# A change to a kernel

A Trainium2 kernel in raw Bass. Each change is traced through the code before it is run; then its result is given, and at the end why.

## The inputs

From the reference program:

~~~python
D_MODEL = 1024
BATCH = 1
SEQ = 1024
DEPTH = 1
CTX_LEN = 256
GRID_W = 64
D_MIX = D_MODEL
D_GMLP = D_MIX // 2
G_A = 4
GA_DIM = D_GMLP // G_A
CHUNK_A = 2 * GRID_W
D_MLSTM = D_MIX - D_GMLP
H_B = 4
HV = D_MLSTM // H_B
HK = HV // 2
D_QK = H_B * HK
CONV_W = 3
CHUNK_B = 128
N_GATES = 4 * H_B
D_IN = 2 * D_GMLP + 2 * D_QK + 2 * D_MLSTM + N_GATES
D_FF = 4 * D_MODEL
ALPHA = (2 * DEPTH) ** 0.25
BETA = (8 * DEPTH) ** -0.25
LN_EPS = 1e-5
_first_inputs = first_inputs
_narrow_inputs = first_inputs
DEPTH_2 = 2
HEAD_DIM = 64
ROT_DIM = HEAD_DIM // 4
ROPE_THETA = 500000.0
BLOCK = 128
NORM_EPS = 1e-6
RWKV_HEADS = 6
RWKV_WIDTH = RWKV_HEADS * HEAD_DIM
DECAY_RANK = 64
ICL_RANK = 64
GN_EPS = 64e-5
DECAY_SCALE = math.exp(-0.5)
DSA_HEADS = 4
DSA_WIDTH = DSA_HEADS * HEAD_DIM
IDX_HEADS = 8
IDX_DIM = 32
IDX_ROT_DIM = IDX_DIM // 4
DSA_TOPK = 256
DIL_WINDOWS = (128, 512, 2048)
DIL_RATES = (1, 4, 16)
DIL_GROUPS = 3
DIL_HEADS_PER_GROUP = 2
PLE_DIM = 256
def setup_inputs(seed=0):
    out = dict(first_inputs(seed))
    for name, value in second_inputs(seed + 1).items():
        if name != "x":
            out[name + "_2"] = value
    return out
def setup_inputs(seed=0):
    import zlib
    import numpy as np
    out = dict(_drawn_inputs(seed))
    spreads = {}
    factors = {'norm_g_2': 8.0,
     'rwkv_w_up_2': 200.0,
     'rwkv_a0_2': 8.0,
     'rwkv_a_up_2': 4.734,
     'rwkv_k_k_2': 200.0,
     'rwkv_k_a_2': 8.0,
     'rwkv_r_k_2': 5.496,
     'rwkv_ln_g_2': 200.0,
     'rwkv_ln_b_2': 200.0,
     'ple_norm_g_2': 200.0,
     'p_2': 57.995,
     'rwkv_w0_2': 39.774,
     'ple_w_gate_2': 64.0,
     'ple_w_proj_2': 58.278}
    for name, (base, spread) in spreads.items():
        noise = np.random.default_rng([zlib.crc32(name.encode()), seed]).standard_normal(out[name].shape)
        drawn = base * np.exp(spread * noise) if base else spread * noise
        out[name] = __import__('jax').numpy.asarray(drawn.astype(out[name].dtype))
    for name, factor in factors.items():
        out[name] = (out[name] * factor).astype(out[name].dtype)
    return out
~~~

## The kernel

This version passes the check below. Parts that the changes do not touch are left out, as marked.

~~~python
# ... lines 1 to 6 stand in the diff
U8 = mybir.dt.uint8
ALU = mybir.AluOpType
ACT = mybir.ActivationFunctionType
X = mybir.AxisListType.X
P = 128
D = 1024
KC = D // P
SEQ = 1024
CTX = 256
NT = SEQ // P
NTC = CTX // P
DMA = 16
COL = 512
D_IN = 2576
H_B, HK, HV = 4, 64, 128
G_A, GA = 4, 128
D_FF = 4096
ALPHA = 2.0 ** 0.25
LN_EPS = 1e-5
VA = HV + 1
BIG = 1e30
ROW_CTX = 1
ROW_LAT = CTX + 3
ROWS_Z1 = CTX + SEQ + 4
START = 80
# ... lines 32 to 57 left out
class Steps:
# ... lines 59 to 66 left out
    def end(self):
        assert self.k == self.n, f"{self.k} steps in a trip, not {self.n}"
# ... lines 69 to 72 left out
def bc_last(ap, n):
    return ap.unsqueeze(2).to_broadcast([ap.shape[0], ap.shape[1], n])
def bc_mid(ap, n):
    return ap.unsqueeze(1).to_broadcast([ap.shape[0], n, ap.shape[1]])
def ada_phase(nc, A, S):
    W = 6 * D
    NCH = W // COL
    with Phase(nc, "ada") as ph:
# ... lines 81 to 85 left out
        acc = ph.ps("acc", [2, 2, COL])
# ... lines 87 to 90 left out
        stored = ph.sem("stored")
        w_v = A["w_ada"][0].rearrange("(k p) n -> p k n", p=P)
        with ph.block() as block:
# ... lines 94 to 111 left out
            def _(pe):
                pe.wait_ge(cond_silu, START + 1)
                with pe.Fori(0, NCH // 2) as i:
                    for j in range(2):
                        pe.wait_ge(w_in[j], START + DMA * i + DMA)
                        pe.wait_ge(summed[j], START + i)
                        for k in range(KC):
                            mm = pe.matmul(acc[:, j, :], scond[:, k, :], w[:, j, k, :], start=k == 0, stop=k == KC - 1)
                        mm.then_inc(w_used[j], 1)
            @block.vector
            def _(dve):
                dve.wait_ge(cond_in, START + 3 * DMA)
                with dve.Fori(0, NCH // 2) as i:
                    for j in range(2):
                        dve.wait_ge(w_used[j], START + i + 1)
                        cols = bass.ds((2 * i + j) * COL, COL)
                        dve.tensor_tensor(mod[:, cols], acc[:, j, :], bias[:, cols], ALU.add).then_inc(summed[j], 1)
# ... lines 129 to 140 left out
        const_in, x_in = ph.sem("const_in"), [ph.sem(f"x_in{k}") for k in range(4)]
# ... lines 142 to 144 left out
        stored = [ph.sem(f"stored{k}") for k in range(4)]
# ... lines 146 to 234 left out
def product(nc, name, hT, nt, tok0, w, kc, chunks, looped):
    with Phase(nc, name) as ph:
        wt = ph.sb("wt", [P, 2, kc, COL])
        ot = ph.sb("ot", [P, 2, nt, COL])
        acc = ph.ps("acc", [P, 8, COL])
# ... lines 240 to 243 left out
        stored = [ph.sem("stored0"), ph.sem("stored1")]
        w_v = w.rearrange("(k p) n -> p k n", p=P)
        half = (nt + 1) // 2
        bank = lambda j, t: (t if nt == 8 else j * nt + t)
        pairs = looped[0] if looped else 0
        tail = [(pairs + n // 2, n % 2) + c for n, c in enumerate(chunks)]
        def steps(eng, body):
# ... lines 251 to 259 left out
        with ph.block() as block:
            @block.sync
            def _(sp):
# ... lines 263 to 265 left out
                steps(sp, load)
            @block.tensor
            def _(pe):
                def body(trip, j, c, width, view):
                    pe.wait_ge(w_in[j], START + DMA * trip + DMA)
                    for t in range(nt):
# ... lines 272 to 276 left out
                        for k in range(kc):
                            mm = pe.matmul(acc[:, bank(j, t), 0:width], hT[:, k, (tok0 + t) * P:(tok0 + t + 1) * P],
                                           wt[:, j, k, 0:width], start=k == 0, stop=k == kc - 1)
                        mm.then_inc(made[j], 1)
                steps(pe, body)
            def copy_tiles(eng, copy, first, out_sem, trip, j, width):
                eng.wait_ge(stored[j], START + DMA * trip)
                for t in range(first, nt, 2):
                    eng.wait_ge(made[j], START + trip * nt + t + 1)
                    copy(ot[:, j, t, 0:width], acc[:, bank(j, t), 0:width]).then_inc(out_sem[j], 1)
            @block.vector
            def _(dve):
                def body(trip, j, c, width, view):
                    copy_tiles(dve, dve.tensor_copy, 0, out_v, trip, j, width)
                steps(dve, body)
            @block.scalar
            def _(act):
# ... lines 294 to 298 left out
                steps(act, body)
# ... lines 300 to 304 left out
def mlstm_prep(nc, A, S, name, nt, row0, chunk0):
    z = S["z1"]
    NJ = 2 * H_B
    with Phase(nc, name) as ph:
# ... lines 309 to 326 left out
        pT = ph.ps("pT", [P, 4, P])
# ... lines 328 to 330 left out
        const_in, in_ = ph.sem("const_in"), [ph.sem("in0"), ph.sem("in1")]
        step = ph.sem("step")
        conv, silu, qk_turned, qkT_ready = ph.sem("conv"), ph.sem("silu"), ph.sem("qk_turned"), ph.sem("qkT_ready")
        gated, absd, expd, logd = ph.sem("gated"), ph.sem("absd"), ph.sem("expd"), ph.sem("logd")
# ... lines 335 to 338 left out
        stored, ones_set = ph.sem("stored"), ph.sem("ones_set")
        N_IN, N_OUT, DVE_STEPS = 5, 4, 26
        with ph.block() as block:
# ... lines 342 to 360 left out
            def _(dve):
                dve.memset(va[:, :, :, HV:VA], 1.0).then_inc(ones_set, 1)
                dve.wait_ge(const_in, START + 10 * DMA)
                with dve.Fori(0, nt // 2) as i:
                    for j in range(2):
# ... lines 366 to 383 left out
                        dve.tensor_tensor(diag[:, :, :], bc_mid(ident[:, :], NJ), bc_last(a[:, :], P), ALU.mult).then_inc(diag_a, 1)
# ... lines 385 to 390 left out
                        dve.tensor_tensor(diag[:, :, :], bc_mid(ident[:, :], NJ), bc_last(sc[:, 1, :], P), ALU.mult).then_inc(diag_g, 1)
# ... lines 392 to 400 left out
                        for d in range(2):
                            for b, sT in enumerate((pT[:, 0:2, :], pa[:, 2, 0:2 * P].rearrange("p (m t) -> p m t", m=2))):
# ... lines 403 to 406 left out
                        for d in range(2):
                            s(dve.tensor_tensor(kw[:, 4 * d:4 * d + 4, :], kh, bc_last(ea[:, 4 * d:4 * d + 4], HK), ALU.mult))
# ... lines 409 to 416 left out
            def _(act):
                with act.Fori(0, nt // 2) as i:
                    for j in range(2):
                        n = 2 * i + j
                        act.wait_ge(gated, START + n + 1)
                        act.activation(lg[:, :], lg[:, :], ACT.Exp, scale=-1.0).then_inc(expd, 1)
                        act.wait_ge(expd, START + n + 1)
# ... lines 424 to 428 left out
                        act.activation(qkT[:, 0:2, :], pT[:, 0:2, :], ACT.Copy, scale=float(HK) ** -0.5)
                        act.activation(qkT[:, 2:4, :], pT[:, 2:4, :], ACT.Copy).then_inc(qkT_ready, 1)
# ... lines 431 to 449 left out
            def _(pe):
                pe.wait_ge(const_in, START + 10 * DMA)
                pe.wait_ge(ones_set, START + 1)
                with pe.Fori(0, nt // 2) as i:
                    for j in range(2):
# ... lines 455 to 461 left out
                        for q in range(4):
                            mm = pe.transpose(pT[:, q, :], qk[:, q * P:(q + 1) * P], ident[:, :])
# ... lines 464 to 474 left out
                        for h in range(H_B):
                            b = 64 * (h % 2)
                            out = pa[:, 2, (h // 2) * P:(h // 2 + 1) * P] if b else pT[:, h // 2, :]
# ... lines 478 to 489 left out
def mlstm_chain(nc, A, S, w_out, w_loaded):
    NJ = 2 * H_B
    with Phase(nc, "chain") as ph:
# ... lines 493 to 511 left out
        stored = [ph.sem("stored0"), ph.sem("stored1")]
# ... lines 513 to 519 left out
        with ph.block() as block:
# ... lines 521 to 532 left out
            def _(dve):
# ... lines 534 to 536 left out
                def output(s, i, k, j):
                    dve.wait_ge(inter_made, START + k + 1)
                    for d in range(2):
                        for b in range(2):
                            hs = slice(4 * d + b, 4 * d + 4, 2)
                            s(dve.tensor_tensor(t[:, hs, :], inter[:, 2 * b + d, 0:2 * VA].rearrange("p (m v) -> p m v", m=2),
                                                bc_last(e[:, 1, hs], VA), ALU.mult))
                    s(dve.tensor_tensor(num[:, j, :, :], num[:, j, :, :], bc_last(e[:, 0, :], VA), ALU.mult))
# ... lines 545 to 549 left out
                    s(dve.tensor_tensor(h[:, j, :, :], t[:, :, 0:HV], bc_last(den[:, :], HV), ALU.mult))
# ... lines 551 to 561 left out
                def state(s, k, j):
# ... lines 563 to 565 left out
                    s(dve.tensor_tensor(own[:, j, :, :], own[:, j, :, :], bc_last(wh[:, 1, :], VA), ALU.mult))
                    s(dve.tensor_tensor(C[:, :, :], C[:, :, :], bc_last(wh[:, 0, :], VA), ALU.mult))
# ... lines 568 to 618 left out
def mid(nc, A, S, ph, w_out, w_loaded, hT):
# ... lines 620 to 634 left out
    const_in, z_in, h_in, x_in = ph.sem("const_in"), *([ph.sem(f"{n}{j}") for j in range(k)] for n, k in (("z_in", 3), ("h_in", 2), ("x_in", 3)))
    stored = [ph.sem(f"stored{j}") for j in range(3)]
# ... lines 637 to 651 left out
    with ph.block() as block:
# ... lines 653 to 711 left out
        def _(dve):
# ... lines 713 to 742 left out
            def rows_out(n):
                j = n % 2
                dve.wait_ge(hs_scaled, START + n + 1)
                dve.wait_ge(o_ready, START + 2 * n + 2)
                if n >= 2:
                    dve.wait_ge(turned, START + turn_index(1, n - 2) + 1)
                dve.tensor_tensor(y[:, j, 512:1024], hh[:, j, 0, :], o[:, j, :], ALU.mult)
                dve.wait_ge(mixed_ready, START + n + 1)
                for q in range(4):
                    ins = dve.scalar_tensor_tensor(y[:, j, group(q)], mixed[:, group(q)], bs[:, q:q + 1], uv[:, n % 3, 0, group(q)], ALU.add, ALU.mult)
                ins.then_inc(y_ready, 1)
# ... lines 754 to 823 left out
        def _(act):
# ... lines 825 to 830 left out
            def groups(n):
# ... lines 832 to 950 left out
        const_in, w_in, x_in, stored = ph.sem("const_in"), *([ph.sem(f"{n}{j}") for j in range(k)] for n, k in (("w_in", 3), ("x_in", 2), ("stored", 2)))
# ... lines 952 to 960 left out
        bank = lambda n: (4, 0, 0, 4)[n // 2] + 2 * (n % 2)
# ... lines 962 to 1272 left out
        zeroed, stored = ph.sem("zeroed"), ph.sem("stored")
# ... lines 1274 to 1303 left out
HD = 64
# ... lines 1305 to 1314 left out
DSA_H = 4
IDX_H, IDX_D = 8, 32
TOPK = 256
# ... lines 1318 to 1321 left out
def rwkv(nc, A, S, l, hT):
    NG = 3
    LV = 5
    with Phase(nc, "rwkv") as ph:
# ... lines 1326 to 1349 left out
        first_in, const_in, in_ = ph.sem("first_in"), ph.sem("const_in"), [ph.sem(f"in{b}") for b in range(4)]
        step = ph.sem("step")
        names = ("wd_turned wdT_ready lowrank pre sig cums cums_out ex_ready fn_ready f_ready x4_ready "
                 "r6_ready ext_ready turned xT_ready scores masked TT_first T_turned LT_ready p_made p_out t_made t_out "
                 "dv_made dv_ready uw_made uw_ready half_made last_made tr_ready r2_ready S_made S_ready y_read zeroed").split()
        (wd_turned, wdT_ready, lowrank, pre, sig, cums, cums_out, ex_ready, fn_ready, f_ready, x4_ready,
         r6_ready, ext_ready, turned, xT_ready, scores, masked, TT_first, T_turned, LT_ready, p_made, p_out, t_made, t_out,
         dv_made, dv_ready, uw_made, uw_ready, half_made, last_made, tr_ready, r2_ready, S_made, S_ready, y_read, zeroed) = (ph.sem(n) for n in names)
        stored = [ph.sem(f"stored{b}") for b in range(4)]
# ... lines 1359 to 1362 left out
        col = lambda h: slice(h * HD, (h + 1) * HD)
# ... lines 1364 to 1366 left out
        with ph.block() as block:
# ... lines 1368 to 1389 left out
            def _(gp):
                def lower(n):
                    for g in range(NG):
                        hs = slice(2 * g, 2 * g + 2)
                        gp.wait_ge(masked, START + n * RWH + 2 * g + 2)
# ... lines 1395 to 1401 left out
                def ends(m):
# ... lines 1403 to 1410 left out
                    gp.tensor_tensor(wv[:, c, :, HD:P], heads(kk[:, m % 4, :]), heads(f[:, 3, :]), ALU.mult)
# ... lines 1412 to 1419 left out
            def _(dve):
# ... lines 1421 to 1474 left out
                def mask(n, h):
# ... lines 1476 to 1478 left out
                    dve.tensor_tensor(mT[:, n % 2, h, :, :], pairs(bk[:, (3, 0, 1, 2, 3, 0)[h], :]), masks[:, :, :], ALU.mult).then_inc(masked, 1)
                def first_pairs(n, g):
                    TT = Tb[:, n % 2, g, 1, :, :]
                    dve.wait_ge(masked, START + n * RWH + 2 * g + 2)
# ... lines 1483 to 1494 left out
                def take_S(n, c):
                    pr, po = half(c)
                    dve.wait_ge(S_made, START + 2 * n + c + 1)
                    dve.tensor_copy(St[po, :], bk[po, 6, 0:RW]).then_inc(S_ready, 1)
# ... lines 1499 to 1505 left out
                def side(n):
                    ahead, behind = n + 1 < NT, n >= 1
                    yield from keys(n + 1) if ahead else range(6)
                    yield from take_tr(n - 1) if behind else range(1)
                    yield from exponents(n + 1) if ahead else range(4)
                    yield from take_S(n - 1, 0) if behind else range(1)
                    yield
                    yield from take_S(n - 1, 1) if behind else range(1)
                    if ahead:
                        yield from scaled(n + 1)
                    if behind:
                        yield from take_y(n - 1)
# ... lines 1518 to 1528 left out
                for n in range(NT + 1):
                    if n < NT:
                        mask(n, 0)
                        mask(n, 1)
# ... lines 1533 to 1535 left out
                    if n < NT:
                        mask(n, 2)
                        mask(n, 3)
                        first_pairs(n, 1)
                        mask(n, 4)
                        mask(n, 5)
                        first_pairs(n, 2)
                    if n <= NT:
                        rest = side(n)
                        if n < NT:
                            for k in range(K):
                                take_P(n, k)
                                next(rest, None)
                                if k % 3 == 2:
                                    next(rest, None)
# ... lines 1551 to 1553 left out
            def _(act):
# ... lines 1555 to 1580 left out
                def take_dv(n):
                    act.wait_ge(dv_made, START + n + 1)
                    act.wait_ge(ext_ready, START + n + 1)
                    act.activation(wv[:, n % 3, :, 0:HD], heads(bk[:, 4, 0:RW]), ACT.Copy).then_inc(dv_ready, 1)
# ... lines 1585 to 1601 left out
                def side(n):
                    yield from take_r2(n - 1) if n >= 1 else range(1)
# ... lines 1604 to 1606 left out
                    if n + 1 < NT:
                        yield from exps(n + 1)
# ... lines 1609 to 1621 left out
                for n in range(NT + 1):
# ... lines 1623 to 1635 left out
                    if n <= NT:
                        rest = side(n)
                        if n < NT:
                            for g in range(NG):
                                take_first(n, g)
                            for k in range(K):
                                take_T(n, k)
                                if k >= 4:
                                    next(rest, None)
# ... lines 1645 to 1647 left out
            def _(pe):
# ... lines 1649 to 1672 left out
                def score(n, h):
# ... lines 1674 to 1677 left out
                    else:
                        pe.wait_ge(masked, START + RWH * n + h - 3)
# ... lines 1680 to 1682 left out
                def turn_first(n, g):
                    pe.wait_ge(TT_first, START + NG * n + g + 1)
                    pe.wait_ge(masked, START + RWH * n + 3 + g)
# ... lines 1686 to 1688 left out
                def make_P(n, k):
# ... lines 1690 to 1692 left out
                    if k == 0:
                        pe.wait_ge(masked, START + RWH * (n + 1))
# ... lines 1695 to 1725 left out
                def outputs(n):
# ... lines 1727 to 1732 left out
                    for h in range(RWH):
                        pe.matmul(bk[:, 7, col(h)], mT[:, n % 2, h, 1, :], uw[:, h, 0:HD], start=h == 0, stop=False, skip_group_check=True)
                        pe.matmul(bk[:, 7, col(h)], mT[:, n % 2, h, 3, :], v[:, h, :], start=False, stop=False, skip_group_check=True)
                def chunk(n, c, hs):
                    pr, po = half(c)
# ... lines 1738 to 1740 left out
                    for h in hs:
                        at = col(h)
                        W = uw[pr, h, HD:P]
# ... lines 1744 to 1746 left out
                        pe.matmul(bk[po, 6, at], be[pr, n % 3, at], uw[pr, h, 0:HD], start=h == 0, stop=False, skip_group_check=True)
                        mm = pe.matmul(bk[po, 6, at], ke[pr, n % 3, at], v[pr, h, :], start=False, stop=False, skip_group_check=True)
                    if hs[-1] == RWH - 1:
                        mm.then_inc(last_made if c else half_made, 1)
                def carry(n, c):
                    pr, po = half(c)
# ... lines 1753 to 1759 left out
                    for h in range(RWH):
                        mm = pe.matmul(bk[po, 6, col(h)], tr[pr, col(h)], St[pr, col(h)], start=False, stop=h == RWH - 1, skip_group_check=True)
# ... lines 1762 to 1782 left out
                for n in range(NT + 1):
                    ahead, behind = n + 1 < NT, n >= 1
                    if n < NT:
                        turns(n)
                    if ahead:
# ... lines 1788 to 1793 left out
                    if ahead:
# ... lines 1795 to 1803 left out
                    if ahead:
                        sums(n + 1)
                    rest = tail(n - 1) if behind else iter(())
                    if n < NT:
# ... lines 1808 to 1810 left out
                        for k in range(K):
                            if k + 1 < K:
                                make_P(n, k + 1)
                            next(rest, None)
# ... lines 1815 to 1824 left out
def dsa_prep(nc, A, S, B):
    with Phase(nc, "dprep") as ph:
# ... lines 1827 to 1829 left out
        kd, ikd = ph.sb("kd", [P, 2, HD]), ph.sb("ikd", [P, 4, IDX_D])
        tmp = ph.sb("tmp", [P, 4, 9 * 8])
        pT = ph.ps("pT", [P, 2, 8, P])
        const_in, in_, step = ph.sem("const_in"), [ph.sem("in0"), ph.sem("in1")], ph.sem("step")
        roped, turned, placed = ph.sem("roped"), ph.sem("turned"), ph.sem("placed")
        STEPS = 15
        with ph.block() as block:
# ... lines 1837 to 1845 left out
            def _(dve):
                dve.wait_ge(const_in, START + 2 * DMA)
                with dve.Fori(0, NT // 2) as i:
                    for j in range(2):
# ... lines 1850 to 1852 left out
                        for c0, nh, w, half, f0 in ((0, 5, HD, 8, 0), (384, 9, IDX_D, 4, 8)):
# ... lines 1854 to 1860 left out
                        s(dve.tensor_scalar(B["iw"][:, bass.ds(n, 1), :], z[:, j, 672:680].unsqueeze(1), float(IDX_H) ** -0.5, None, ALU.mult))
# ... lines 1862 to 1864 left out
            def _(pe):
                pe.wait_ge(const_in, START + 2 * DMA)
                with pe.Fori(0, NT // 2) as i:
                    for j in range(2):
# ... lines 1869 to 1872 left out
                        for q, x in enumerate(src):
                            mm = pe.transpose(pT[:, j, q, :], x, ident[:, :])
                        mm.then_inc(turned, 1)
            @block.scalar
            def _(act):
                with act.Fori(0, NT // 2) as i:
                    for j in range(2):
                        n = 2 * i + j
                        act.wait_ge(in_[j], START + (i + 1) * DMA)
                        act.activation(B["v"][:, bass.ds(n, 1), :], z[:, j, 320:384].unsqueeze(1), ACT.Copy)
                        act.activation(B["g"][:, bass.ds(n, 1), :], z[:, j, 680:936].unsqueeze(1), ACT.Silu)
                        act.wait_ge(turned, START + n + 1)
                        at = bass.ds(n * P, P)
                        act.activation(B["qT"][:, :, at], pT[:, j, 0:2, :], ACT.Copy)
                        act.activation(B["kT"][:, at], pT[:, j, 2, :], ACT.Copy)
                        act.activation(B["iqT"][:, :, at], pT[:, j, 3:5, :], ACT.Copy)
                        act.activation(B["ikT"][:, at], pT[:, j, 5, :], ACT.Copy).then_inc(placed, 1)
T0 = TOPK // P
NS = NT - T0
BISECT = 32
def dsa_scores(nc, A, S, B, sc):
    with Phase(nc, "dsc") as ph:
        causal = ph.sb("causal", [P, P])
        rl = ph.sb("rl", [P, 2, SEQ])
        acc = ph.ps("acc", [P, 4, 2, COL])
        const_in, made, relu, summed, step = (ph.sem(n) for n in ("const_in", "made", "relu", "summed", "step"))
        with ph.block() as block:
# ... lines 1900 to 1903 left out
            def _(pe):
                m = 0
                for t in range(T0, NT):
                    L = (t + 1) * P
                    for h in range(IDX_H):
# ... lines 1909 to 1912 left out
                        for c in range(0, L, COL):
                            w = min(COL, L - c)
                            mm = pe.matmul(acc[:, r, c // COL, 0:w], B["iqT"][pr, h // 4, t * P:(t + 1) * P], B["ikT"][pr, c:c + w],
# ... lines 1916 to 1919 left out
            def _(act):
                m = 0
                for t in range(T0, NT):
                    L = (t + 1) * P
                    for h in range(IDX_H):
# ... lines 1925 to 1927 left out
                        act.activation(rl[:, m % 2, 0:L], acc[:, h % 4, :, :].rearrange("p a n -> p (a n)")[:, 0:L], ACT.Relu,
# ... lines 1929 to 1931 left out
            def _(dve):
                dve.wait_ge(const_in, START + DMA)
                m, st = 0, 0
                for t in range(T0, NT):
                    L = (t + 1) * P
                    x, q = sc[t - T0], t - T0
                    for h in range(IDX_H):
                        dve.wait_ge(relu, START + m + 1)
                        iw = B["iw"][:, t, h:h + 1]
                        if h == 0:
                            dve.tensor_scalar(x[:, :], rl[:, m % 2, 0:L], iw, None, ALU.mult).then_inc(summed, 1)
                        else:
                            dve.wait_ge(summed, START + m)
                            dve.scalar_tensor_tensor(x[:, :], rl[:, m % 2, 0:L], iw, x[:, :], ALU.mult, ALU.add).then_inc(summed, 1)
                        m += 1
                    dve.wait_ge(summed, START + m)
                    dve.tensor_reduce(B["lo"][:, q:q + 1], x[:, :], X, ALU.min).then_inc(step, 1)
                    dve.tensor_reduce(B["hi"][:, q:q + 1], x[:, :], X, ALU.max).then_inc(step, 1)
                    st += 2
                    dve.wait_ge(step, START + st)
                    dve.tensor_tensor(x[:, t * P:L], x[:, t * P:L], causal[:, :], ALU.add).then_inc(step, 1)
                    st += 1
                dve.wait_ge(step, START + st)
def dsa_search(ph, B, sc):
# ... lines 1956 to 1959 left out
    lo, hi = B["lo"], B["hi"]
    PRE, PER = 8, 6 + NS
    def search(dve):
        s = Steps(dve, step, 0, PRE)
        s(dve.tensor_tensor(w[:, :], hi[:, :], lo[:, :], ALU.subtract))
        s(dve.scalar_tensor_tensor(cnt[:, :], lo[:, :], -1.0, lo[:, :], ALU.mult, ALU.max))
        s(dve.tensor_scalar(cnt[:, :], cnt[:, :], 1e-6, 1e-35, ALU.mult, ALU.add))
        s(dve.tensor_tensor(w[:, :], w[:, :], cnt[:, :], ALU.add))
        s(dve.tensor_tensor(lo[:, :], lo[:, :], w[:, :], ALU.subtract))
        s(dve.tensor_tensor(mid[:, :], lo[:, :], hi[:, :], ALU.add))
        s(dve.tensor_scalar(mid[:, :], mid[:, :], 0.5, None, ALU.mult))
        s(dve.memset(cnt[:, :], 0.0))
        s.end()
        with dve.Fori(0, BISECT) as i:
            s = Steps(dve, step, 0, PER)
            s.base = PRE + i * PER
            for q in range(NS):
                L = (q + T0 + 1) * P
                s(dve.tensor_scalar(junk[:, q % 2, 0:L], sc[q][:, :], mid[:, q:q + 1], 0.0, ALU.is_gt, ALU.add, accum_out=cnt[:, q:q + 1]))
            s(dve.tensor_scalar(ge[:, :], cnt[:, :], float(TOPK), None, ALU.is_ge))
            s(dve.tensor_scalar(lt[:, :], cnt[:, :], float(TOPK), None, ALU.is_lt))
            s.settle(passed)
            s(dve.copy_predicated(lo[:, :], ge[:, :], mid[:, :]))
            s.settle(passed)
            s(dve.copy_predicated(hi[:, :], lt[:, :], mid[:, :]))
            s(dve.tensor_tensor(mid[:, :], lo[:, :], hi[:, :], ALU.add))
# ... lines 1986 to 1993 stand in the diff
        ones = ph.sb("ones", [P, SEQ])
        gt, cand, pre = ph.sb("gt", [P, 2, SEQ]), ph.sb("cand", [P, SEQ]), ph.sb("pre", [P, 2, SEQ])
        mask = ph.sb("mask", [P, 2, SEQ])
        need = ph.sb("need", [P, 1])
        att = ph.sb("att", [P, 3, SEQ])
        nm, l = ph.sb("nm", [P, NM]), ph.sb("l", [P, NM])
        pT = ph.sb("pT", [P, 2, 4, P])
        o = ph.sb("o", [P, 2, DSA_H, HD])
        acc = ph.ps("acc", [P, 2, 2, COL])
        tp = ph.ps("tp", [P, 2, 4, P])
        po = ph.ps("po", [P, 2, 512])
        const_in, ones_set, step, gstep, made, masked, expd, turned, pT_ready, o_made, inv_ready, o_read, row_done, chosen, mask_ready = (
            ph.sem(n) for n in ("const_in ones_set step gstep made masked expd turned pT_ready o_made inv_ready o_read row_done chosen "
                                "mask_ready").split())
# ... lines 2008 to 2014 stand in the diff
        with ph.block() as block:
            @block.sync
# ... lines 2017 to 2032 stand in the diff
                        pe.wait_ge(masked, START + m - 1)
                    for c in range(0, L, COL):
                        w = min(COL, L - c)
                        mm = pe.matmul(acc[:, m % 2, c // COL, 0:w], B["qT"][pr, h // 2, t * P:(t + 1) * P], B["kT"][pr, c:c + w], start=True, stop=True)
                    mm.then_inc(made, 1)
                def turn(k):
                    m, b0, nb = groups[k]
                    pe.wait_ge(expd, START + m + 1)
                    if k >= 2:
                        pe.wait_ge(pT_ready, START + k - 1)
                    for b in range(nb):
                        mm = pe.transpose(tp[:, k % 2, b, :], att[:, m % 3, (b0 + b) * P:(b0 + b + 1) * P], ident[:, :])
# ... lines 2045 to 2064 stand in the diff
                            values(k - 1)
                        k += 1
                values(k - 1)
            @block.gpsimd
            def _(gp):
                count = [0]
                def s(ins):
                    count[0] += 1
                    ins.then_inc(gstep, 1)
# ... lines 2074 to 2090 stand in the diff
            def _(dve):
                count = [0]
                def s(ins):
# ... lines 2094 to 2105 stand in the diff
                    s(dve.scalar_tensor_tensor(cand[:, 0:L], x[:, :], lo, g, ALU.is_gt, ALU.subtract))
                    yield
# ... lines 2108 to 2151 stand in the diff
                def take(k):
                    nb = groups[k][2]
                    act.wait_ge(turned, START + k + 1)
                    act.activation(pT[:, k % 2, 0:nb, :], tp[:, k % 2, 0:nb, :], ACT.Copy).then_inc(pT_ready, 1)
                exps(0)
                k = 0
                for m in range(NM):
                    if m + 1 < NM:
                        exps(m + 1)
                    while k < len(groups) and groups[k][0] == m:
                        take(k)
                        k += 1
def dil_views(rows, gi):
    if RATES[gi] == 1:
        return [(slice(0, P), slice(0, NT), rows.rearrange("(n p) c -> p n c", p=P))]
    if RATES[gi] == 4:
        v = rows.rearrange("(b j r) c -> b j r c", r=4, j=P)
        return [(slice(0, P), slice(b, NT, 2), v[b]) for b in range(2)]
    v = rows.rearrange("(j n m) c -> m j n c", n=NT, m=2)
    return [(slice(64 * m, 64 * m + 64), slice(0, NT), v[m]) for m in range(2)]
def tail_weights(ph):
    return {"out": ph.sb("w_out", [P, KC, D]), "gate": ph.sb("w_gate", [P, KC, D]), "proj": ph.sb("w_proj", [P, 2, D]),
            "pT": ph.sb("pT", [P, 2, SEQ]), "loaded": [ph.sem("w_loaded0"), ph.sem("w_loaded1")]}
def dilated(nc, A, S, l, W):
    NG = 3
    with Phase(nc, "dil") as ph:
# ... lines 2178 to 2180 left out
        z = ph.sb("z", [P, NG, NT, 6, HD])
        tmp = ph.sb("tmp", [P, 2, 4, NT, 4, 8])
        qk = ph.sb("qk", [P, 2, 2, NT, P])
        att = ph.sb("att", [P, 4, 2, 2 * P])
        pT = ph.sb("pT", [P, 2, 4, P])
# ... lines 2186 to 2189 left out
        po = ph.ps("po", [P, 512])
        const_in, rope_step, gstep, turned_qk, qk_ready = (ph.sem(n) for n in "const_in rope_step gstep turned_qk qk_ready".split())
        roped = [ph.sem(f"roped{gi}") for gi in range(NG)]
        made, masked, expd, turned_p, pT_ready, o_made, o_out, stored = (
            ph.sem(n) for n in "made masked expd turned_p pT_ready o_made o_out stored".split())
# ... lines 2195 to 2198 left out
        n_in = lambda gi: len(dil_views(S["y2"], gi))
# ... lines 2200 to 2212 left out
        with ph.block() as block:
            @block.sync
            def _(sp):
# ... lines 2216 to 2228 left out
                for k, (dst, src) in enumerate(((W["out"], A["w_out_2"][l]), (W["gate"], A["ple_w_gate_2"][l]))):
# ... lines 2230 to 2232 left out
                sp.dma_start(W["pT"][:, :, :], A["pT_2"][l].rearrange("(k p) t -> p k t", p=P)).then_inc(W["loaded"][1], DMA)
# ... lines 2234 to 2249 left out
            def _(dve):
                def take_scores(m):
# ... lines 2252 to 2257 left out
                    for h in range(2):
                        ins = dve.tensor_tensor_reduce(att[:, a, h, 0:w], pa[:, m % 2, h, 0:w], mk, -float(HD) ** -0.5, BIG, ALU.add, ALU.min,
                                                       o[:, gi, n, P + h:P + h + 1])
                    ins.then_inc(masked, 1)
                def take_o(m):
                    gi, n = divmod(m, NT)
                    dve.wait_ge(o_made, START + m + 1)
                    dve.wait_ge(expd, START + m + 1)
                    dve.tensor_copy(o[:, gi, n, 0:P], po[:, 0:P]).then_inc(o_out, 1)
# ... lines 2267 to 2276 left out
            def _(act):
# ... lines 2278 to 2283 left out
                def exps(m):
                    gi, n = divmod(m, NT)
                    w = wide(m)
                    act.wait_ge(masked, START + m + 1)
                    for h in range(2):
                        ins = act.activation(att[:, m % 4, h, 0:w], att[:, m % 4, h, 0:w], ACT.Exp, scale=-1.0, bias=o[:, gi, n, P + h:P + h + 1],
                                             accum_out=o[:, gi, n, P + 2 + h:P + 3 + h])
                    ins.then_inc(expd, 1)
                def take_pT(m):
                    k = wide(m) // P
                    act.wait_ge(turned_p, START + m + 1)
                    if m >= 2:
                        act.wait_ge(o_made, START + m - 1)
                    act.activation(pT[:, m % 2, 0:2 * k, :], pt[:, m % 2, 0:2 * k, :], ACT.Copy).then_inc(pT_ready, 1)
# ... lines 2298 to 2307 left out
            def _(pe):
# ... lines 2309 to 2317 left out
                def scores(m):
                    gi, n = divmod(m, NT)
                    pe.wait_ge(qk_ready, START + m // 2 + 1)
                    if m >= 2:
                        pe.wait_ge(masked, START + m - 1)
# ... lines 2323 to 2328 left out
                def turn_p(m):
                    k = wide(m) // P
                    pe.wait_ge(expd, START + m + 1)
                    if m >= 2:
                        pe.wait_ge(pT_ready, START + m - 1)
                    for h in range(2):
                        for b in range(k):
                            mm = pe.transpose(pt[:, m % 2, k * h + b, :], att[:, m % 4, h, b * P:(b + 1) * P], ident[:, :])
                    mm.then_inc(turned_p, 1)
                def values(m):
# ... lines 2339 to 2344 left out
                    for h in range(2):
                        for b in range(k):
                            mm = pe.matmul(po[:, h * HD:(h + 1) * HD], pT[:, m % 2, k * h + b, :], z[:, gi, n + 1 - k + b, 4 + h, :],
                                           start=b == 0, stop=b == k - 1)
                    mm.then_inc(o_made, 1)
# ... lines 2350 to 2363 left out
def tail(nc, A, S, l, ph, W, hT, out):
# ... lines 2365 to 2384 left out
    const_in, ml_in = ph.sem("const_in"), ph.sem("ml_in")
    y_in, x_in = [ph.sem("y_in0"), ph.sem("y_in1")], [ph.sem(f"x_in{k}") for k in range(4)]
    stored = [ph.sem(f"stored{k}") for k in range(4)]
# ... lines 2388 to 2404 left out
    with ph.block() as block:
        @block.sync
        def _(sp):
            def load(n):
# ... lines 2409 to 2415 left out
                sp.dma_start(yr[:, n % 2, RW:RW + 256], S["y2"][at, :]).then_inc(y_in[n % 2], DMA)
# ... lines 2417 to 2432 left out
            for q, n in enumerate(("ln_g", "ln_b")):
# ... lines 2434 to 2445 left out
        def _(gp):
# ... lines 2447 to 2452 left out
            for n in range(NT):
# ... lines 2454 to 2457 left out
                s(gp.tensor_tensor(heads(V), heads(V), bc_last(y1[:, j, RW:RW + RWH], HD), ALU.mult))
# ... lines 2459 to 2466 left out
        def _(dve):
# ... lines 2468 to 2482 left out
            def center(n):
# ... lines 2484 to 2487 left out
                s(dve.tensor_scalar(m6[:, :], m6[:, :], -1.0 / HD, None, ALU.mult))
# ... lines 2489 to 2491 left out
                s(dve.tensor_tensor(heads(yc[:, j, :]), y, bc_last(m6[:, :], HD), ALU.add))
                s(dve.tensor_tensor(yr[:, j, 0:RW], yc[:, j, :], yc[:, j, :], ALU.mult))
                s(dve.tensor_reduce(v6[:, j, :], heads(yr[:, j, 0:RW]), X, ALU.add))
                dve.tensor_scalar(v6[:, j, :], v6[:, j, :], 1.0 / HD, GN_EPS, ALU.mult, ALU.add).then_inc(var3, 1)
            def spread(n):
# ... lines 2497 to 2499 left out
                dve.tensor_tensor(heads(yc[:, j, :]), heads(yc[:, j, :]), bc_last(v6[:, j, :], HD), ALU.mult).then_inc(normed, 1)
            def merge(n):
# ... lines 2502 to 2504 left out
                dve.tensor_tensor(Y.rearrange("p (b h c) -> p b h c", b=3, h=2), yd[:, n, :, 0:P].rearrange("p b (h c) -> p b h c", h=2),
                                  ew[:, n, :, :].unsqueeze(3).to_broadcast([P, 3, 2, HD]), ALU.mult).then_inc(scaled_y, 1)
# ... lines 2507 to 2623 left out
        def _(pe):
# ... lines 2625 to 2654 left out
            def proj_product(n):
# ... lines 2656 to 2658 left out
                for c in range(2):
                    for q in range(2):
                        mm = pe.matmul(wp[:, c, :], W["pT"][:, q, n * P:(n + 1) * P], W["proj"][:, q, c * COL:(c + 1) * COL], start=q == 0, stop=q == 1)
# ... lines 2662 to 2681 left out
def win2(nc, A, S, name, l, hT, chunks, beside):
    SHIFTED = ("r", "k", "v", "g", "low")
    NCH = len(chunks)
    order = [i for i, c in enumerate(chunks) if c[0] in SHIFTED]
    with Phase(nc, name) as ph:
# ... lines 2687 to 2693 left out
        acc = ph.ps("acc", [P, NT, COL])
        w_in, out, stored = ([ph.sem(f"{n}{j}") for j in range(2)] for n in ("w_in", "out", "stored"))
        const_in, made, zp_in, step, shifted, shaped, n6_ready, root, kk_ready, kk_stored = (
            ph.sem(n) for n in "const_in made zp_in step shifted shaped n6_ready root kk_ready kk_stored".split())
# ... lines 2698 to 2712 left out
        with ph.block() as block:
            @block.sync
            def _(sp):
# ... lines 2716 to 2722 left out
                for q, i in enumerate(order):
# ... lines 2724 to 2727 left out
                for i, (kind, c, w) in enumerate(chunks):
# ... lines 2729 to 2751 left out
            def _(pe):
                for i, (kind, c, w) in enumerate(chunks):
                    j = i % 2
                    pe.wait_ge(w_in[j], START + (i // 2 + 1) * DMA)
                    for t in range(NT):
                        if i >= 1:
                            pe.wait_ge(out[1 - j], START + (i - 1) // 2 * NT + t + 1)
                        for k in range(KC):
                            mm = pe.matmul(acc[:, t, 0:w], hT[:, k, t * P:(t + 1) * P], wt[:, j, k, 0:w], start=k == 0, stop=k == KC - 1)
                        mm.then_inc(made, 1)
            @block.scalar
            def _(act):
# ... lines 2764 to 2768 left out
                for i, (kind, c, w) in enumerate(chunks):
# ... lines 2770 to 2774 left out
                    for t in range(NT):
                        act.wait_ge(made, START + i * NT + t + 1)
                        act.activation(ot[:, j, t, 0:w], acc[:, t, 0:w], ACT.Silu if kind == "gate" else ACT.Copy).then_inc(out[j], 1)
# ... lines 2778 to 2813 left out
def layer(nc, A, S, l, hT, out):
    z2 = S["z2"][1:SEQ + 1, :]
    with ExitStack() as st:
        win2(nc, A, S, "win2a", l, hT, [("r", 0, RW), ("k", RW, RW), ("", DSA0, DSA_IN // 2), ("", DSA0 + DSA_IN // 2, DSA_IN // 2)], None)
        sb = lambda n, sh: st.enter_context(nc.sbuf_tensor(f"{n}_{l}", sh, F32))
        B = {"qT": sb("d_qT", [P, 2, SEQ]), "kT": sb("d_kT", [P, SEQ]), "iqT": sb("d_iqT", [P, 2, SEQ]), "ikT": sb("d_ikT", [P, SEQ]),
# ... lines 2820 to 2858 left out
    orders = []
# ... lines 2860 to 2874 left out
    S = scratch(nc)
# ... lines 2876 to 2896 left out
~~~

## The check

Each version is built for the chip and then run in the instruction-level simulator with its race detector on. The run must end, and the outputs must be finite and agree with the reference within bounds. A version can fail by a data race, a semaphore race, a deadlock, NaN or inf, wrong values, a read of memory that it has not written, or a refusal by the build. The simulator fills memory that was never written with NaN and refuses most reads of bytes that still belong to an earlier tile.

## Change 1, to the kernel above

~~~diff
--- before.py
+++ after.py
@@ -1,6 +1,7 @@
 from collections import Counter
 from contextlib import ExitStack
 import numpy as np
+from itertools import chain
 import concourse.bass as bass
 from concourse import mybir
 F32 = mybir.dt.float32
@@ -1986,8 +1987,10 @@
             s(dve.tensor_scalar(mid[:, :], mid[:, :], 0.5, None, ALU.mult))
             s.end()
     return search
+TILE_ORDER = list(range(T0)) + list(range(NT - 1, T0 - 1, -1))
 def dsa_attend(nc, A, S, B, sc):
     NM = NT * DSA_H
+    BUSY = (8, 1, 1, 1, 1, 1, 2, 3) + (1,) * 12
     with Phase(nc, "datt") as ph:
         ident = ph.sb("ident", [P, P])
         causal = ph.sb("causal", [P, P])
@@ -2008,7 +2011,7 @@
         stored = [ph.sem("stored0"), ph.sem("stored1")]
         groups = []
         for m in range(NM):
-            t = m // DSA_H
+            t = TILE_ORDER[m // DSA_H]
             for b0 in range(0, t + 1, 4):
                 groups.append((m, b0, min(4, t + 1 - b0)))
         upto = lambda m: sum(1 for g in groups if g[0] <= m)
@@ -2017,16 +2020,18 @@
             def _(sp):
                 sp.dma_start(causal[:, :], A["causal_ts"]).then_inc(const_in, DMA)
                 sp.dma_start(ident[:, :], A["ident"]).then_inc(const_in, DMA)
-                for t in range(NT):
-                    sp.wait_ge(row_done, START + t + 1)
-                    sp.dma_start(S["y2"][t * P:(t + 1) * P, :], o[:, t % 2, :, :].rearrange("p h c -> p (h c)")).then_inc(stored[t % 2], DMA)
+                for i, t in enumerate(TILE_ORDER):
+                    sp.wait_ge(row_done, START + i + 1)
+                    sp.dma_start(S["y2"][t * P:(t + 1) * P, :], o[:, i % 2, :, :].rearrange("p h c -> p (h c)")).then_inc(stored[i % 2], DMA)
                 for j in range(2):
                     sp.wait_ge(stored[j], START + NT // 2 * DMA)
             @block.tensor
             def _(pe):
-                pe.wait_ge(const_in, START + 2 * DMA)
+                def keep_busy(n):
+                    for _ in range(n):
+                        pe.matmul(po[:, 1, 256:512], B["v"][:, 0:2, :].rearrange("p b c -> p (b c)"), B["g"][:, 0, :], start=True, stop=True)
                 def scores(m):
-                    t, h = m // DSA_H, m % DSA_H
+                    t, h = TILE_ORDER[m // DSA_H], m % DSA_H
                     L = (t + 1) * P
                     pr = slice(64 * (h % 2), 64 * (h % 2) + 64)
                     if m >= 2:
@@ -2045,20 +2050,24 @@
                     mm.then_inc(turned, 1)
                 def values(k):
                     m, b0, nb = groups[k]
-                    t, h = m // DSA_H, m % DSA_H
+                    i, h = m // DSA_H, m % DSA_H
+                    t = TILE_ORDER[i]
                     pe.wait_ge(pT_ready, START + k + 1)
-                    if b0 == 0 and h == 0 and t >= 2:
-                        pe.wait_ge(o_read, START + t - 1)
+                    if b0 == 0 and h == 0 and i >= 2:
+                        pe.wait_ge(o_read, START + i - 1)
                     for b in range(nb):
-                        mm = pe.matmul(po[:, t % 2, h * HD:(h + 1) * HD], pT[:, k % 2, b, :], B["v"][:, b0 + b, :], start=b0 + b == 0, stop=b0 + b == t)
+                        mm = pe.matmul(po[:, i % 2, h * HD:(h + 1) * HD], pT[:, k % 2, b, :], B["v"][:, b0 + b, :], start=b0 + b == 0, stop=b0 + b == t)
                     if h == DSA_H - 1 and b0 + nb == t + 1:
                         mm.then_inc(o_made, 1)
                 scores(0)
                 scores(1)
+                pe.wait_ge(const_in, START + 2 * DMA)
                 k = 0
                 for m in range(NM):
                     if m + 2 < NM:
                         scores(m + 2)
+                    if m < len(BUSY):
+                        keep_busy(BUSY[m])
                     while k < len(groups) and groups[k][0] == m:
                         turn(k)
                         if k >= 1:
@@ -2074,17 +2083,17 @@
                     gp.wait_ge(gstep, START + count[0])
                 gp.memset(ones[:, :], 1.0).then_inc(ones_set, 1)
                 gp.wait_ge(const_in, START + 2 * DMA)
-                for t in range(NT):
-                    L, j = (t + 1) * P, t % 2
+                for i, t in enumerate(TILE_ORDER):
+                    L, j = (t + 1) * P, i % 2
                     mk = mask[:, j, :]
-                    if t >= 2:
-                        gp.wait_ge(masked, START + DSA_H * (t - 1))
+                    if i >= 2:
+                        gp.wait_ge(masked, START + DSA_H * (i - 1))
                     if t < T0:
                         if t > 0:
                             s(gp.memset(mk[:, 0:t * P], 0.0))
                         gp.tensor_copy(mk[:, t * P:L], causal[:, :]).then_inc(mask_ready, 1)
                         continue
-                    gp.wait_ge(chosen, START + t - T0 + 1)
+                    gp.wait_ge(chosen, START + i - T0 + 1)
                     s(gp.tensor_tensor(mk[:, 0:L], pre[:, j, 0:L], gt[:, j, 0:L], ALU.add))
                     gp.tensor_scalar(mk[:, 0:L], mk[:, 0:L], -1.0, BIG, ALU.add, ALU.mult).then_inc(mask_ready, 1)
             @block.vector
@@ -2094,12 +2103,13 @@
                     count[0] += 1
                     ins.then_inc(step, 1)
                     dve.wait_ge(step, START + count[0])
-                def choose(t):
-                    L, j, q = (t + 1) * P, t % 2, t - T0
+                def choose(i):
+                    t, j = TILE_ORDER[i], i % 2
+                    L, q = (t + 1) * P, t - T0
                     x, lo, hi = sc[q], B["lo"][:, q:q + 1], B["hi"][:, q:q + 1]
                     g, p_ = gt[:, j, 0:L], pre[:, j, 0:L]
-                    if t >= T0 + 2:
-                        dve.wait_ge(mask_ready, START + t - 1)
+                    if i >= T0 + 2:
+                        dve.wait_ge(mask_ready, START + i - 1)
                     s(dve.tensor_scalar(g, x[:, :], hi, 0.0, ALU.is_gt, ALU.add, accum_out=need[:, :]))
                     s(dve.tensor_scalar(need[:, :], need[:, :], -1.0, float(TOPK), ALU.mult, ALU.add))
                     yield
@@ -2108,44 +2118,43 @@
                     s(dve.tensor_tensor_scan(p_, ones[:, 0:L], cand[:, 0:L], 0.0, ALU.mult, ALU.add))
                     yield
                     dve.scalar_tensor_tensor(p_, p_, need[:, 0:1], cand[:, 0:L], ALU.is_le, ALU.mult).then_inc(chosen, 1)
-                    dve.wait_ge(chosen, START + q + 1)
+                    dve.wait_ge(chosen, START + i - T0 + 1)
                     yield
                 def attend(m):
-                    t = m // DSA_H
-                    L = (t + 1) * P
-                    dve.wait_ge(mask_ready, START + t + 1)
+                    i = m // DSA_H
+                    L = (TILE_ORDER[i] + 1) * P
+                    dve.wait_ge(mask_ready, START + i + 1)
                     dve.wait_ge(made, START + m + 1)
                     if m >= 3:
                         dve.wait_ge(turned, START + upto(m - 3))
-                    dve.tensor_tensor_reduce(att[:, m % 3, 0:L], acc[:, m % 2, :, :].rearrange("p a n -> p (a n)")[:, 0:L], mask[:, t % 2, 0:L],
+                    dve.tensor_tensor_reduce(att[:, m % 3, 0:L], acc[:, m % 2, :, :].rearrange("p a n -> p (a n)")[:, 0:L], mask[:, i % 2, 0:L],
                                              -float(HD) ** -0.5, BIG, ALU.add, ALU.min, nm[:, m:m + 1]).then_inc(masked, 1)
-                def rows_out(t):
-                    dve.wait_ge(o_made, START + t + 1)
-                    dve.wait_ge(expd, START + DSA_H * (t + 1))
-                    ls = l[:, DSA_H * t:DSA_H * (t + 1)]
+                def rows_out(i):
+                    dve.wait_ge(o_made, START + i + 1)
+                    dve.wait_ge(expd, START + DSA_H * (i + 1))
+                    ls = l[:, DSA_H * i:DSA_H * (i + 1)]
                     dve.reciprocal(ls, ls).then_inc(inv_ready, 1)
-                    if t >= 2:
-                        dve.wait_ge(stored[t % 2], START + t // 2 * DMA)
-                    dve.wait_ge(inv_ready, START + t + 1)
-                    dve.tensor_tensor(o[:, t % 2, :, :], po[:, t % 2, 0:256].rearrange("p (h c) -> p h c", h=DSA_H), bc_last(ls, HD), ALU.mult).then_inc(o_read, 1)
-                    dve.wait_ge(o_read, START + t + 1)
-                    dve.tensor_tensor(o[:, t % 2, :, :].rearrange("p h c -> p (h c)"), o[:, t % 2, :, :].rearrange("p h c -> p (h c)"), B["g"][:, t, :],
-                                      ALU.mult).then_inc(row_done, 1)
+                    if i >= 2:
+                        dve.wait_ge(stored[i % 2], START + i // 2 * DMA)
+                    dve.wait_ge(inv_ready, START + i + 1)
+                    dve.tensor_tensor(o[:, i % 2, :, :], po[:, i % 2, 0:256].rearrange("p (h c) -> p h c", h=DSA_H), bc_last(ls, HD), ALU.mult).then_inc(o_read, 1)
+                    dve.wait_ge(o_read, START + i + 1)
+                    dve.tensor_tensor(o[:, i % 2, :, :].rearrange("p h c -> p (h c)"), o[:, i % 2, :, :].rearrange("p h c -> p (h c)"),
+                                      B["g"][:, TILE_ORDER[i], :], ALU.mult).then_inc(row_done, 1)
                 dve.wait_ge(ones_set, START + 1)
-                ahead = iter(())
+                steps = chain.from_iterable(choose(i) for i in range(T0, NT))
                 for m in range(NM):
-                    t, h = m // DSA_H, m % DSA_H
-                    if h == 0:
-                        ahead = choose(t + 1) if T0 <= t + 1 < NT else iter(())
+                    i, h = m // DSA_H, m % DSA_H
                     attend(m)
-                    next(ahead, None)
-                    if h == 1 and t >= 1:
-                        rows_out(t - 1)
+                    if not (i == 1 and h < 2):
+                        next(steps, None)
+                    if h == 1 and i >= 1:
+                        rows_out(i - 1)
                 rows_out(NT - 1)
             @block.scalar
             def _(act):
                 def exps(m):
-                    t = m // DSA_H
+                    t = TILE_ORDER[m // DSA_H]
                     a = att[:, m % 3, 0:(t + 1) * P]
                     act.wait_ge(masked, START + m + 1)
                     act.activation(a, a, ACT.Exp, scale=-1.0, bias=nm[:, m:m + 1], accum_out=l[:, m:m + 1]).then_inc(expd, 1)
~~~

### Trace

1. Hunks in order.
 - Import of `chain`.
 - `TILE_ORDER` is [0,1,7,6,5,4,3,2]. `BUSY` has 8+12 = 20 entries, so it covers m = 0..19.
 - `groups` takes its t from the order.
 - sync: the slots of `o` and `stored` go by position i, the DRAM rows by t.
 - PE: new `keep_busy` writes `po[:, 1, 256:512]`; `scores` and `values` are remapped; the `const_in` wait moves below `scores(0)`, `scores(1)`.
 - gpsimd: `mask`, `masked`, `mask_ready`, `chosen` go by i.
 - DVE: `choose`, `attend`, `rows_out` go by i; one chained generator replaces the per-tile one.
 - ACT: `exps` width comes from the order.

2. sync. Position i stores from `o[:, i % 2]` after `row_done` i+1, into rows t. The order is a permutation, and each parity gets four stores, so `START + NT // 2 * DMA` still matches. `rows_out(i)` waits for `stored[i % 2]` at i//2·DMA before it overwrites slot i%2: i=2 waits for one store, i=7 for three. The count agrees.

3. The moved wait. `scores` reads `B["qT"]` and `B["kT"]`, which come from dprep and not from a load of this phase. The first reader of `ident` is `turn(0)`, after the moved wait. Are the `keep_busy` operands legal? `B["v"][:, 0:2, :]` is 128×128, `B["g"][:, 0, :]` is 128×256, and the output is 128×256 fp32, within one bank. dprep's ACT writes both operands. This is legal and the operands are written.

4. gpsimd and `choose`. Does the generator deliver in time? It yields four times per tile. m=0..3 finish `choose(2)`, so `chosen` is 1. m=4,5 are skipped. m=6..9 finish `choose(3)`, m=10..13 `choose(4)`, m=14..17 `choose(5)`, m=18..21 `choose(6)`, m=22..25 `choose(7)`.
 - `attend(8)` needs `mask_ready` 3: gpsimd i=2 waits for `masked` 4 and `chosen` 1, both met.
 - `attend(12)` needs `mask_ready` 4: `masked` 8 and `chosen` 2, met by m=9.
 - `attend(16)` needs `chosen` 3, met at m=13. `attend(28)` needs `chosen` 6, met at m=25.
 - `choose(4)` starts at m=10 and waits for `mask_ready` 3, already required by `attend(8)`. `choose(7)` starts at m=22 and waits for 6, already required by `attend(20)`.
No cycle here. The reuse of `gt` and `pre` slots is covered by the wait `START + i - 1`.

5. `groups` and `att`. For i=2 (t=7) each head has two groups of 4; for i=3 (t=6) groups of 4 and 3; for t=3 and t=2 one group. `attend(m)` waits for `turned` at `upto(m - 3)`, computed from the same list. `turn(k)` follows `values(k-2)` on PE, so `take(k)` cannot overwrite a live `pT` slot. These counts hold.

6. `keep_busy` and the readers of `po`. Per partition `po` is 2×512 fp32, so `po[:, 1, :]` is one 2 KiB bank. Odd positions keep their attention output in its columns 0..255; `keep_busy` writes columns 256..511 of the same bank. Does anything keep DVE's read of columns 0..255 apart from that write?
 DVE at m=9 (i=2, h=1) issues `attend(9)`, then a `choose(3)` step, then `rows_out(1)`. This waits for `o_made` 2, `expd` 8 and `inv_ready` 2, and reads `po[:, 1, 0:256]`.
 PE at m=8 issues `turn`, whose following `values` closes m=7 and raises `o_made` to 2. At m=9 it issues `scores(11)`, which waits for `masked` START+10, that is `attend(9)`, and then `keep_busy(1)`.
 So after `attend(9)` both engines are free: `keep_busy` at m=9 has no wait on `o_read`, and `rows_out(1)` waits on nothing that `keep_busy` signals, since its matmul has no increment.

7. Could another wait order them? `values` waits for `o_read` only at `b0 == 0 and h == 0 and i >= 2`. For i=2 it is `START + 1`, which concerns `rows_out(0)` and bank 0. The wait for `o_read` 2 comes at i=3, in m=12. `keep_busy` at m=10 follows `scores(12)`, which waits for `masked` 11; `attend(10)` comes after `rows_out(1)`, so that one is ordered. Only the m=9 write is loose. The same happens at m=17 with `rows_out(3)`, since `BUSY[17]` is 1. The Trainium skill's PSUM page states that a TensorE write and a VectorE read in one bank and quadrant collide even at disjoint columns, and that the guard must go by bank. The pair is unordered.

8. `keep_busy` and open accumulations. Is a group in bank 1 ever open across it? i=1 has one group per head, closed inside one `values` call. i=3, t=6, m=12: let a be its first group. PE issues `turn(a)`, `values(a-1)`, `turn(a+1)`, `values(a)`. `values(a)` adds blocks 0..3 with start at block 0 and no stop. At m=13 comes `scores(15)`, `keep_busy(1)` with `start=True`, `turn(a+2)`, and only then `values(a+1)` with blocks 4..6 and `start=False`.
 By the Trainium skill's PSUM rules, a first-flag matmul clears the written bits of the whole 2 KiB bank in the quadrants it writes. Block 4 of head 0 then overwrites the sum of blocks 0..3. The same occurs at m=14, 15 and 16 for heads 1..3. Row tile 6 would lose most of its numerator while `l` keeps the full denominator: finite and wrong.

9. Would the builder object to a new start inside the open group? Other matmuls pass `skip_group_check=True` and this one does not; what that check covers, and where it runs, is not printed, so it stays open.

10. Weighing. Two faults come from the same spare columns. The unordered bank access between PE's `keep_busy` at m=9 and DVE's read in `rows_out(1)` lies at position 2, before the lost partial sum at m=12..16, and a race detector meets it during the run, ahead of any comparison of outputs. If the detector looks at bytes only, the wrong values of step 8 remain. The remapped semaphores and the generator close. The forecast is a race on PSUM bank `po[:, 1]`, with wrong values behind it.

Verdict before the run: it fails with a data race (chance of passing: 5 in 100).

### Result

The version failed with a data race.

~~~text
PsumBankConflict: PSUM bank conflict (core 0): DVE READ(datt_po) and the earlier PE WRITE(datt_po) both use PSUM bank 7, partitions 0-31, and nothing orders them: the earlier instruction is PE instruction #3272 and engine DVE is only synchronized with PE instructions through #3261.
Prior Instruction I-9340 :  PE Matmult out=[dt.float32@datt_po_set+768:[[1024, 128], [1, 256]]] in=[dt.float32@d_g_0_set:[[2048, 128], [1, 256]], dt.float32@d_v_0_set:[[512, 128], [1, 128]]] start_tensor_calc=True stop_tensor_calc=True tile_size=(128, 128) tile_position=(0, 0) 
Current Instruction I-9884 : DVE TensorTensor wait:S[datt_inv_ready]>=82 out=[dt.float32@datt_o_set+256:[[512, 128], [1, 256]]] in=[dt.float32@datt_po_set+512:[[1024, 128], [1, 256]], dt.float32@datt_l_set+4:[[32, 128], [1, 4], [0, 64]]] op=AluOpType.mult  update:S[datt_o_read]++1
~~~

## Trying a fix

Step 6 found it: DVE's read in `rows_out(1)` (`datt_inv_ready` 82) meets the m=9 `keep_busy` write at `datt_po_set+768`, PE #3272, eleven after the `o_made` matmul #3261. Moving the filler to the `tp` slot free for `turn(k)` also cures step 8.

~~~diff
--- before.py
+++ after.py
@@ -2028,7 +2028,7 @@
             @block.tensor
             def _(pe):
-                def keep_busy(n):
+                def keep_busy(n, k):
                     for _ in range(n):
-                        pe.matmul(po[:, 1, 256:512], B["v"][:, 0:2, :].rearrange("p b c -> p (b c)"), B["g"][:, 0, :], start=True, stop=True)
+                        pe.matmul(tp[:, k % 2, 0:2, :].rearrange("p b c -> p (b c)"), B["v"][:, 0:2, :].rearrange("p b c -> p (b c)"), B["g"][:, 0, :], start=True, stop=True)
                 def scores(m):
                     t, h = TILE_ORDER[m // DSA_H], m % DSA_H
@@ -2068,5 +2068,5 @@
                         scores(m + 2)
                     if m < len(BUSY):
-                        keep_busy(BUSY[m])
+                        keep_busy(BUSY[m], k)
                     while k < len(groups) and groups[k][0] == m:
                         turn(k)
~~~

Before `keep_busy` with k of at least 2, PE has run `values(k - 2)`, whose `pT_ready` wait orders ACT's read of slot k % 2. `turn(k)` then overwrites every block that `take(k)` reads, and no sum stays open in `tp`. Each slot is one bank, and no semaphore count or PSUM total changes. What remains is an operand-shape refusal or a fault hidden behind the first one; the traced counts make both unlikely. Chance of passing: 90 in 100.

The patched version passed the check.

The run confirms the forecast: nothing unordered is left, no later fault appears and the outputs agree; the patched version was not run on a chip. The patch cures both faults, since no `keep_busy` matmul touches `po` any more. It adds no wait and keeps `BUSY` and every place of the filler. It gives up only the spare columns of `po`, and the code shows no other place to mend.

## Why change 1 failed

The rule comes from the message and from the Trainium skill's PSUM page: a TensorE write and a VectorE read in one bank and quadrant collide even at disjoint columns. By that page an overlap in time raises a collision error on the hardware, and the colliding read mostly returns wrong data. The unchanged kernel had no such matmul; before reusing a bank of `po`, its `values` waited for `o_read`.

The trace in hindsight. Steps 6 and 7 decided it, and they hold: the pair they name is the pair that was stopped. The result settles step 10's doubt whether the detector sees only bytes: it goes by bank. Step 8's second fault is sound by the skill's written-bits rule but was not run, since the stop came at m=9. The patched version lacks it: its fillers write `tp`, where no sum is open. The m=17 race with `rows_out(3)` is likewise not run and also gone. Step 9's question is answered for the build, which let the version through to the run; whether a group check during the run would object stays open.

To carry over. When filler matmuls are put into spare columns of a PSUM bank in use, check by bank and quadrant and not by column: each must be ordered against every other engine's reads and writes there, and none with `start=True` may run there while an accumulation is still open.
